# A change to a kernel

A Trainium2 kernel in Tile. Each change is traced through the code before it is run; then its result is given, and at the end why.

## The inputs

From the reference program:

~~~python
D_MODEL = 1024
BATCH = 1
SEQ = 256
DEPTH = 2
GRID_W = 64
CTX_LEN = 256
EPS = 1e-6
MLSTM_HEADS = 8
MLSTM_DQK = 64
MLSTM_DV = 64
MLSTM_CONV = 3
MLSTM_CHUNK = 64
DIFF_HEADS = 4
DIFF_DQK = 64
DIFF_DV = 128
ROPE_BASE = 10000.0
Q_BLOCK = 128
CONV_WIDTH = 31
D_FF = 2816
N_EXPERTS = 8
TOP_K = 2
D_FF_EXPERT = 2816
MOE_BLOCK = 128
MQK = MLSTM_HEADS * MLSTM_DQK
MV = MLSTM_HEADS * MLSTM_DV
MG = 4 * MLSTM_HEADS
DQK = DIFF_HEADS * 2 * DIFF_DQK
DVW = DIFF_HEADS * DIFF_DV
OFF_MQ = 0
OFF_MK = OFF_MQ + MQK
OFF_MV = OFF_MK + MQK
OFF_MO = OFF_MV + MV
OFF_MG = OFF_MO + MV
OFF_DQ = OFF_MG + MG
OFF_DK = OFF_DQ + DQK
OFF_DV = OFF_DK + DQK
IN0_WIDTH = OFF_DV + DVW
MIX0_WIDTH = MV + DVW
kernel_name = 'hybrid_mlstm_diffattn_conformer_moe_dit'
F32 = jnp.float32
~~~

The reference program's inputs, by name, type and shape:

~~~text
x: float32 [1, 256, 1024]
c: float32 [1, 1024]
ctx: float32 [1, 256, 1024]
c_ctx: float32 [1024]
l0_mod_w: float32 [1024, 6144]
l0_mod_b: float32 [6144]
l0_mix_pre_g: float32 [1024]
l0_mix_post_g: float32 [1024]
l0_w_in: float32 [1024, 3616]
l0_mlstm_gate_b: float32 [32]
l0_mlstm_conv_w: float32 [3, 1024]
l0_mlstm_norm_g: float32 [512]
l0_lambda_q1: float32 [64]
l0_lambda_k1: float32 [64]
l0_lambda_q2: float32 [64]
l0_lambda_k2: float32 [64]
l0_diff_norm_g: float32 [512]
l0_w_out: float32 [1024, 1024]
l0_ffn_pre_g: float32 [1024]
l0_ffn_post_g: float32 [1024]
l0_ffn_w1: float32 [1024, 2816]
l0_ffn_w3: float32 [1024, 2816]
l0_ffn_w2: float32 [2816, 1024]
l1_mod_w: float32 [1024, 6144]
l1_mod_b: float32 [6144]
l1_mix_pre_g: float32 [1024]
l1_mix_post_g: float32 [1024]
l1_conv_pw1_w: float32 [1024, 2048]
l1_conv_pw1_b: float32 [2048]
l1_conv_dw_w: float32 [31, 1024]
l1_conv_dw_b: float32 [1024]
l1_conv_ln_g: float32 [1024]
l1_conv_ln_b: float32 [1024]
l1_conv_pw2_w: float32 [1024, 1024]
l1_conv_pw2_b: float32 [1024]
l1_ffn_pre_g: float32 [1024]
l1_ffn_post_g: float32 [1024]
l1_router_w: float32 [1024, 8]
l1_moe_w1: float32 [8, 1024, 2816]
l1_moe_w3: float32 [8, 1024, 2816]
l1_moe_w2: float32 [8, 2816, 1024]
~~~

## The kernel

This version passes the check below. Parts that the changes do not touch are left out, as marked.

~~~python
import math
from contextlib import ExitStack
import numpy as np
import concourse.bass as bass
import concourse.tile as tile
from concourse import mybir
from concourse._compat import with_exitstack
F32 = mybir.dt.float32
F32R = mybir.dt.float32r
I32 = mybir.dt.int32
U32 = mybir.dt.uint32
AF = mybir.ActivationFunctionType
ALU = mybir.AluOpType
AX = mybir.AxisListType
P = 128
D = 1024
KT = D // P
T = 256
TT = T // P
S = 512
DFF = 2816
NE = 8
EPS = 1e-6
NEG = -1.0e30
LAM_INIT = 0.8 - 0.6 * math.exp(-0.3 * 0)
UW = 2048
HW = T + 32
NV = 2
# ... lines 29 to 45 left out
CST, CST_W = _const_layout()
CST_A = CST["cos"][0]
CST_B = CST["mask"][0]
def _constants():
    c = np.zeros((P, CST_W), np.float32)
    def put(n, a):
        o, w = CST[n]
        c[: a.shape[0], o : o + w] = a
# ... lines 54 to 59 left out
    inv = (f32(10000.0) ** (-np.arange(0, 32, 2, dtype=f32) / f32(32))).astype(f32)
# ... lines 61 to 87 left out
COL, COL_W = _col_layout()
def _columns(i):
    c = np.zeros((P, COL_W), np.float32)
    def put(n, a):
        o, w = COL[n]
        c[: a.shape[0], o : o + w] = a
    def v(a):
        a = np.asarray(a).reshape(-1)
        return a.reshape(-1, P).T
# ... lines 97 to 122 left out
    def add(key, a):
        idx[key] = len(us)
        us.append(np.asarray(a).reshape(P, -1))
    def wst(w, c0):
        return w[:, c0 : c0 + 256].reshape(KT, P, 2, P).transpose(1, 2, 0, 3)
    def wst8(w, c0):
        return w[:, c0 : c0 + 256].reshape(KT, P, 256).transpose(1, 0, 2)
    def tst(w, k0, c0, n=512):
        nk = UW // n
        return w[k0 * P : (k0 + nk) * P, c0 : c0 + n].reshape(nk, P, n).transpose(1, 0, 2)
# ... lines 133 to 183 left out
def build(ctx: ExitStack, tc: tile.TileContext, d, unit, dbg=None):
    nc = tc.nc
    dbg = dbg or (lambda *a: None)
    sb = ctx.enter_context(tc.tile_pool(name="sb", bufs=1))
    ps = ctx.enter_context(tc.tile_pool(name="ps", bufs=4, space=bass.MemoryType.PSUM))
    ctr = [0]
    def nm(s):
        ctr[0] += 1
        return f"{s}_{ctr[0]}"
# ... lines 193 to 195 left out
    RING = {"raw": 4, "whi": 4, "wlo": 4}
    pos_ = {"raw": 0, "whi": 0, "wlo": 0}
    def tl(shape, tag, dt=F32, bufs=1):
        pool = sb
        for n, tags in (("l0", L0), ("l1", L1)):
            if tag in tags:
                pool, bufs = pools[n], tags[tag]
        return pool.tile(shape, dt, tag=tag, name=nm(tag), bufs=RING.get(tag, bufs))
    HW_ = UW // 2
    def ring(tag, dt=F32, w=UW):
        n2 = L1[tag + "2"] if "l1" in pools else 0
        q = pos_[tag] % (RING[tag] + n2)
        pos_[tag] += 1
        return tl([P, w], tag if q < RING[tag] else tag + "2", dt)
    def open_pool(n):
        pools[n] = tc.tile_pool(name=n, bufs=1)
        guard = pools[n]
        pools[n] = guard.__enter__()
        return guard
    def pm(tag="mm"):
        return ps.tile([P, 512], F32, tag=tag, name=nm(tag))
    V, A, G, PE = nc.vector, nc.scalar, nc.gpsimd, nc.tensor
    def mm(out, lhsT, rhs, start, stop):
        PE.matmul(out, lhsT, rhs, start=start, stop=stop)
    def f(ap):
        return ap.bitcast(F32)
    guard = open_pool("l0")
    xt = tl([P, TT, D], "x")
# ... lines 224 to 233 left out
    def late_loads():
        nc.sync.dma_start(cst2, d["cst"][:, CST_A:CST_B])
        nc.sync.dma_start(mask0, d["cst"][:, CST_B:])
    def K(n, a=0, b=None):
        o, w = CST[n]
        src, o = (cst, o) if o < CST_A else (cst2, o - CST_A)
        return src[:, o + a : o + (w if b is None else b)]
    def C(n, a=0, b=None):
        o, w = COL[n]
        return col[:, o + a : o + (w if b is None else b)]
    ident = K("ident")
# ... lines 245 to 249 left out
    room = []
    def raw(key, src=None):
        src = d["w"][unit[key]] if src is None else src
        tag = room.pop(0) if room else "raw"
        if tag == "xn":
            t = [tl([P, HW_], tag, bufs=2) for _ in range(2)]
            for q in range(2):
                nc.sync.dma_start(t[q], src[:, HW_ * q : HW_ * q + HW_])
            return t
        t = ring("raw") if tag == "raw" else tl([P, UW], tag)
        nc.sync.dma_start(t, src)
        return t[:, :HW_], t[:, HW_:]
    pre = {}
    def split(key, tag=None):
        if key in pre:
            return pre.pop(key)
        return halves(raw(key), tag)
    def ready(*keys):
        for k in keys:
            pre[k] = split(k)
    def half(r, q, room=None):
        cq = slice(HW_ * q, HW_ * q + HW_)
        rq = r[q]
        if room is None:
            hi = ring("whi", F32R, HW_)
            lo = ring("wlo", F32R, HW_)
        else:
            hi, lo = (t[:, cq] for t in room)
        A.copy(hi, rq)
        V.tensor_tensor(lo, rq, f(hi), ALU.subtract)
        return hi, lo
    def halves(r, tag=None):
        room = None if tag is None else [tl([P, UW], tag, F32R) for _ in range(2)]
        return [half(r, q, room) for q in range(2)]
    class Ahead:
        def __init__(self, keys):
            self.todo = [(k, q) for k in keys for q in range(2)]
            self.have = {}
        def step(self, n=1):
            for k, q in self.todo[:n]:
                if (k, q) in self.have:
                    continue
                if q == 0:
                    self.r = raw(k)
                self.have[k, q] = half(self.r, q)
            del self.todo[:n]
        def get(self, k, q):
            while (k, q) not in self.have:
                self.step()
            return self.have.pop((k, q))
    def by_k(half, n):
        return [t.rearrange("p (k c) -> p k c", k=n) for t in half]
    def hilo(src, hi, lo):
        A.copy(hi, src)
        V.tensor_tensor(lo, src, f(hi), ALU.subtract)
# ... lines 305 to 307 left out
    def modulation_input():
        A.activation(sct, C("c", 0, 16), AF.Tanh, scale=0.5)
        V.tensor_scalar(sct, sct, 1.0, 0.5, ALU.add, ALU.mult)
        V.tensor_tensor(sc, sct, C("c", 0, 16), ALU.mult)
        V.tensor_copy(scb[:, :, 0:16], sc[:, 0:8].unsqueeze(2).to_broadcast([P, KT, 16]))
        V.tensor_copy(scb[:, :, 16:32], sc[:, 8:16].unsqueeze(2).to_broadcast([P, KT, 16]))
    modc = [tl([P, 48], "modc0"), tl([P, 48], "modc1")]
    ugain = tl([P, 2, KT], "ugain")
    ushift = tl([P, 2, KT], "ushift")
    def mod_finish(l, g, pr, bank="aux"):
        rt = tl([P, 512], "cv", bufs=2)
        A.copy(rt, pr)
        pt = pm(bank)
        for b in range(4):
            PE.transpose(pt[:, P * b : P * b + P], rt[:, P * b : P * b + P], ident)
        v = pt.rearrange("p (b c i) -> p b c i", b=4, c=4)
        w = slice(16 * g, 16 * g + 16)
        mb = C("modb%d" % l)[:, w].rearrange("p (c b) -> p b c", b=4)
        V.tensor_tensor(modc[l][:, w].rearrange("p (c b) -> p b c", b=4), v[:, :, :, 0], mb, ALU.add)
    def mod_first(k, r):
        pr = pm("aux")
        for q in range(2):
            for c in range(4):
                kk = 2 * c + q
                mm(pr[32 * c : 32 * c + 32, :T], scb[:, kk, :], r[c // 2][:, T * (kk % 4) : T * (kk % 4) + T], q == 0, q == 1)
        rt = tl([P, T], "v32", bufs=2)
        A.copy(rt, pr[:, :T])
        return k, rt
    def mod_second(k, rt):
        pt = pm("aux")
        for s in range(2):
            mm(pt[:, 2 * s : 2 * s + 2], rt[:, P * s : P * s + P], K("msel"), True, True)
        b = C("modb0")
        V.tensor_scalar(ushift[:, :, k], pt[:, 0:2], b[:, k : k + 1], None, ALU.add)
        V.tensor_scalar(ugain[:, :, k], pt[:, 2:4], b[:, 8 + k : 9 + k], 1.0, ALU.add, ALU.add)
        V.tensor_scalar(ugain[:, :, k], ugain[:, :, k], C("g00", k, k + 1), None, ALU.mult)
    def mod_steps(l, g):
        pr = pm("mm")
        for k in range(KT):
            r = raw(("mod", l, g, k))
            for c in range(4):
                mm(pr[32 * c : 32 * c + 32, :], scb[:, k, :], r[c // 2][:, 512 * (c % 2) : 512 * (c % 2) + 512], k == 0, k == KT - 1)
            if k < KT - 1:
                yield
        mod_finish(l, g, pr)
        yield
    def mod_steps_v(l, g):
        acc = [tl([P, UW // 2], "xn", bufs=2) for _ in range(2)]
# ... lines 356 to 371 left out
    def fill(n=1000):
        while background and n > 0:
            if next(background[0], 0) == 0:
                background.pop(0)
            else:
                n -= 1
    def gain(g, scale):
        t = tl([P, 8], nm("gain"))
        V.scalar_tensor_tensor(t, scale, 1.0, g, ALU.add, ALU.mult)
        return t
    def rowb(colv, tag="gp"):
        t = tl([P, D], tag)
        for h in range(2):
            p_ = pm("aux")
            for k in range(4):
                PE.transpose(p_[:, P * k : P * k + P], colv[:, 4 * h + k : 4 * h + k + 1].to_broadcast([P, P]), ident)
            A.copy(t[:, 512 * h : 512 * h + 512], p_)
        return t
    def split_k(t):
        return [t[:, k, :] for k in range(t.shape[1])]
    def rstd_tok(ss, n, width):
        m = tl([P, n], nm("ms"))
        V.tensor_scalar(m, ss, 1.0 / width, EPS, ALU.mult, ALU.add)
        r = tl([P, n], nm("rs"))
        G.tensor_tensor(r, m, mhalf[:, :n], ALU.pow)
        return r
    def normed(src, t):
        ss = tl([P, 3], nm("ss"))
        for c in range(2):
            jk = tl([P, 512], "cvt", mybir.dt.bfloat16, bufs=2)
            A.activation(jk, src[:, t, 512 * c : 512 * c + 512], AF.Square, accum_out=ss[:, c : c + 1])
        V.tensor_tensor(ss[:, 2:3], ss[:, 0:1], ss[:, 1:2], ALU.add)
        r = rstd_tok(ss[:, 2:3], 1, D)
        xs = tl([P, D], "xn", bufs=2)
        for c in range(2):
            cs = slice(512 * c, 512 * c + 512)
            V.tensor_scalar(xs[:, cs], src[:, t, cs], r, None, ALU.mult)
        return xs
    def turn(xs, evac):
        for kp in range(KT // 2):
            pt = pm("aux")
            for j in range(2):
                for t in range(TT):
                    kk = P * (2 * kp + j)
                    PE.transpose(pt[:, T * j + P * t : T * j + P * t + P], xs[t][:, kk : kk + P], ident)
            evac(kp, pt)
    def turn_norm(src, evac):
        turn([normed(src, t) for t in range(TT)], evac)
    def affine(kp, src, gcol, scol, hi2, lo2, keep=None):
        v = tl([P, 2, T], "cv", bufs=2) if keep is None else keep[:, 2 * kp : 2 * kp + 2, :]
        for j in range(2):
            k = 2 * kp + j
            A.activation(v[:, j], src[:, j], AF.Identity, bias=scol[:, k : k + 1], scale=gcol[:, k : k + 1])
        V.tensor_copy(hi2, v)
        V.tensor_tensor(lo2, v, f(hi2), ALU.subtract)
    def prenorm(src, gcol, scol, hi, lo, keep=None):
        def evac(kp, pt):
            k2 = slice(2 * kp, 2 * kp + 2)
            affine(kp, pt.rearrange("p (j t) -> p j t", j=2), gcol, scol, hi[:, k2], lo[:, k2], keep)
        turn_norm(src, evac)
    def postnorm(ys, gp):
        for t in range(TT):
            ss = tl([P, 3], nm("ss"))
            w = tl([P, D], "xn", bufs=2)
            for c in range(2):
                cs = slice(512 * c, 512 * c + 512)
                jk = tl([P, 512], "cvt", mybir.dt.bfloat16, bufs=2)
                A.activation(jk, ys[t][c], AF.Square, accum_out=ss[:, c : c + 1])
                V.tensor_tensor(w[:, cs], ys[t][c], gp[:, cs], ALU.mult)
            V.tensor_tensor(ss[:, 2:3], ss[:, 0:1], ss[:, 1:2], ALU.add)
            r = rstd_tok(ss[:, 2:3], 1, D)
            for c in range(2):
                cs = slice(512 * c, 512 * c + 512)
                V.scalar_tensor_tensor(xt[:, t, cs], w[:, cs], r, xt[:, t, cs], ALU.mult, ALU.add)
    def rms_part(src, o):
        jk = tl([P, 512], "cvt", mybir.dt.bfloat16, bufs=2)
        A.activation(jk, src, AF.Square, scale=D**-0.5, accum_out=o)
    def rms_inv(ss):
        m = tl([P, 1], nm("ms"))
        V.tensor_scalar(m, ss[:, 0:1], ss[:, 1:2], EPS, ALU.add, ALU.add)
        r = tl([P, 1], nm("rs"))
        G.tensor_tensor(r, m, mhalf[:, :1], ALU.pow)
        return r
    class Norms:
        def __init__(self, ys, gp):
            self.ys, self.gp = ys, gp
            self.w = [tl([P, D], "xn", bufs=2) for _ in range(TT)]
            self.sy, self.sx = ([tl([P, 2], nm("ss")) for _ in range(TT)] for _ in range(2))
        def part(self, src, o):
            jk = tl([P, 512], "cvt", mybir.dt.bfloat16, bufs=2)
            A.activation(jk, src, AF.Square, scale=D**-0.5, accum_out=o)
        def inv(self, ss):
            m = tl([P, 1], nm("ms"))
            V.tensor_scalar(m, ss[:, 0:1], ss[:, 1:2], EPS, ALU.add, ALU.add)
            r = tl([P, 1], nm("rs"))
            G.tensor_tensor(r, m, mhalf[:, :1], ALU.pow)
            return r
        def y(self, t, c):
            self.part(self.ys[t][c], self.sy[t][:, c : c + 1])
            cs = slice(512 * c, 512 * c + 512)
            V.tensor_tensor(self.w[t][:, cs], self.ys[t][c], self.gp[:, cs], ALU.mult)
        def x(self, t):
            r = self.inv(self.sy[t])
            for c in range(2):
                cs = slice(512 * c, 512 * c + 512)
                V.scalar_tensor_tensor(xt[:, t, cs], self.w[t][:, cs], r, xt[:, t, cs], ALU.mult, ALU.add)
                self.part(xt[:, t, cs], self.sx[t][:, c : c + 1])
        def over(self, t, r):
            xs = tl([P, D], "xn", bufs=2)
            V.tensor_scalar(xs[:, :512], xt[:, t, :512], r, None, ALU.mult)
            A.mul(xs[:, 512:], xt[:, t, 512:], r)
            return xs
    def turned(src):
        out = []
        for b in range(2):
            pt = pm("aux")
            for k in range(4):
                kk = P * (4 * b + k)
                PE.transpose(pt[:, P * k : P * k + P], src[:, kk : kk + P], ident)
            out.append(pt.rearrange("p (k t) -> p k t", k=4))
        return out
    def fence_after(*ins):
        fence = ExitStack()
        for i in ins:
            fence.enter_context(tc.issue_after(i.ins))
        return fence
    def boundary(ys, gp, evac, lo_part):
        N = Norms(ys, gp)
        N.y(0, 0)
        N.y(0, 1)
        N.x(0)
        r = N.inv(N.sx[0])
        N.y(1, 0)
        xs0 = N.over(0, r)
        N.y(1, 1)
        b0 = turned(xs0)
        e0 = evac(0, 0, b0[0])
        N.x(1)
        r = N.inv(N.sx[1])
        lo_part(0, 0, e0)
        e1 = evac(0, 1, b0[1])
        b1 = turned(N.over(1, r))
        e0 = evac(1, 0, b1[0])
        lo_part(1, 0, e0)
        e2 = evac(1, 1, b1[1])
        lo_part(0, 1, e1)
        return fence_after(*lo_part(1, 1, e2))
    def modulate(gcol, scol, hi, lo):
        def evac(t, b, pt):
            v = tl([P, 4, P], "cv", bufs=2)
            for j in range(4):
                k = 4 * b + j
                i = A.activation(v[:, j], pt[:, j], AF.Identity, bias=scol[:, k : k + 1], scale=gcol[:, k : k + 1])
            return v, i
        def lo_part(t, b, v):
            for h in range(2):
                o = (slice(None), slice(4 * b + 2 * h, 4 * b + 2 * h + 2), slice(P * t, P * t + P))
                vh = v[0][:, 2 * h : 2 * h + 2]
                V.tensor_copy(hi[o], vh)
                i = V.tensor_tensor(lo[o], vh, f(hi)[o], ALU.subtract)
            return v[1], i
        return evac, lo_part
    ET = mybir.EngineType
    def in_order(*engines):
        return tc.manual_schedule(engines=set(engines or (ET.PE, ET.DVE, ET.Activation)))
    xT = [tl([P, KT, T], "W8") for _ in range(2)]
    def keep_x(z):
        return lambda kp, pt: V.tensor_copy(xT[z][:, 2 * kp : 2 * kp + 2, :], pt.rearrange("p (j t) -> p j t", j=2))
    uh2 = [tl([P, 4, S], "U8", F32R) for _ in range(2)]
    ul2 = [tl([P, 4, S], t, F32R) for t in ("U8", "W8")]
    uh = [uh2[k // 4][:, k % 4, :] for k in range(KT)]
    ul = [ul2[k // 4][:, k % 4, :] for k in range(KT)]
    def modulated(z, kp):
        k2, tz = slice(2 * kp % 4, 2 * kp % 4 + 2), slice(T * z, T * z + T)
        affine(kp, xT[z][:, 2 * kp : 2 * kp + 2, :], ugain[:, z], ushift[:, z], uh2[kp // 2][:, k2, tz], ul2[kp // 2][:, k2, tz])
    vc_ = tl([P, 24, 66], "W8")
# ... lines 548 to 553 left out
    def tstat_half(pv, half, kk0, ts):
        h, l = by_k(half, 2)
        for t in ts:
            ts_ = slice(P * t, P * t + P)
            for k in range(2):
                kk = kk0 + k
                mm(pv[t], uh[kk][:, ts_], h[:, k], kk == 0, False)
                mm(pv[t], uh[kk][:, ts_], l[:, k], False, False)
                mm(pv[t], ul[kk][:, ts_], h[:, k], False, kk == KT - 1)
# ... lines 563 to 579 left out
    W = halves(rv)
# ... lines 581 to 622 left out
    def wstat(half, out, n0, n1):
        h, l = by_k(half, KT)
        for k in range(KT):
            mm(out, h[:, k], uh[k][:, n0:n1], k == 0, False)
            mm(out, h[:, k], ul[k][:, n0:n1], False, False)
            mm(out, l[:, k], uh[k][:, n0:n1], False, k == KT - 1)
    qq = tl([P, 2, 4, T], "W8")
    qT, dqT = qq[:, 0], qq[:, 1]
    for j2 in range(2):
        W = split(("q", j2))
# ... lines 633 to 664 left out
    IG = tl([8, 2, S], "pT", bufs=2)
    LF = tl([8, 2, S], "pT", bufs=2)
# ... lines 667 to 672 left out
    A.activation(r8a, r8a, AF.Exp, scale=-1.0)
    A.activation(r8a, r8a, AF.Ln, bias=onec[:8])
    V.scalar_tensor_tensor(LF, LF, 0.0, r8a, ALU.min, ALU.subtract)
    def rev(ap):
        return bass.AP(tensor=ap.tensor, offset=ap.offset + ap.shape[1] - 1, ap=[list(ap.ap[0]), [-1, ap.shape[1]]])
    BC = r8b
# ... lines 679 to 685 left out
    CS = r8a
# ... lines 687 to 696 left out
    MR = tl([8, 2, T], "cv", bufs=2)
    for dr in range(2):
        src, dst = CS[:, dr, 0:T], MR[:, dr, :]
# ... lines 700 to 702 left out
    EM = tl([8, 2, T], "cv", bufs=2)
    V.tensor_tensor(EM, BC[:, :, 0:T], MR, ALU.add)
    A.activation(EM, EM, AF.Exp, scale=-1.0)
# ... lines 706 to 709 left out
    WI = tl([8, 2, T], "cvt", bufs=2)
# ... lines 711 to 731 left out
    for j2 in range(2):
        W = split(("k", j2))
# ... lines 734 to 748 left out
    def tstat4(key, evac):
        pv = [pm("mm") for _ in range(4)]
        for j in range(2):
            W = split((key, j))
            fill(1)
            for q in range(2):
                tstat_half(pv, W[q], 4 * j + 2 * q, range(4))
        for t in range(4):
            evac(t, pv[t])
# ... lines 758 to 776 left out
    def rope(src, dst):
        a = tl([P, T], "cvt", bufs=2)
        b = tl([P, T], "cvt", bufs=2)
        V.tensor_tensor(a, src, K("cos"), ALU.mult)
        V.stream_shuffle(b, src, [(i + 16) % 32 for i in range(32)])
        V.tensor_tensor(b, b, K("sin"), ALU.mult)
        V.tensor_tensor(dst, a, b, ALU.add)
    for j2 in range(2):
        W = split(("dq", j2))
# ... lines 786 to 794 left out
    for j2 in range(2):
        W = split(("dk", j2))
# ... lines 797 to 808 left out
    for j2 in range(2):
        W = split(("o", j2))
# ... lines 811 to 821 left out
    BLK = ([(0, 0), (0, 1), (1, 0)], [(0, 1), (1, 0), (1, 1)])
# ... lines 823 to 825 left out
    def state_query(i):
        pw = pm("aux")
        sel = selp[:, P * i : P * i + P]
        mm(pw, sel, WIh, True, False)
        mm(pw, sel, WIl, False, True)
        V.tensor_tensor(qw[:, i], pw.rearrange("p (r t) -> p r t", r=2), qT[:, i, :].unsqueeze(1).to_broadcast([P, 2, T]), ALU.mult)
# ... lines 832 to 887 left out
    def head_norm_t(src, r):
        c = src.shape[2]
        w = tl([P, TT, P], "v32", bufs=2)
        V.tensor_tensor(w.rearrange("p t (c e) -> p t c e", c=c), src, r.unsqueeze(3).to_broadcast([P, TT, c, P // c]), ALU.mult)
        pt = pm("aux")
        for t in range(TT):
            PE.transpose(pt[:, P * t : P * t + P], w[:, t, :], ident)
        return pt[:, :T]
    def pair_rstd(i):
        m = tl([P, TT, 2], nm("pm"))
        V.tensor_scalar(m, ssm[:, :, 2 * i : 2 * i + 2], 1.0 / 64, EPS, ALU.mult, ALU.add)
        r = tl([P, TT, 2], nm("pr"))
        G.tensor_tensor(r, m, mhalf[:, 0:4].rearrange("p (t c) -> p t c", t=TT), ALU.pow)
        return r
    def pair_out(i, r):
        pt = head_norm_t(hm[:, :, 2 * i : 2 * i + 2, :], r)
        v = tl([P, T], "v32", bufs=2)
        V.tensor_tensor(v, pt, sgo[:, i, :], ALU.mult)
        hilo(v, mh[:, i, :], ml[:, i, :])
# ... lines 907 to 937 left out
    def diff_b(h, t):
        e = ess.pop((h, t))
        if t == 0:
            pTs[h] = tl([P, 4, T], "pT", bufs=2)
        pt = pm("aux")
        for kt in range(4):
            PE.transpose(pt[:, P * kt : P * kt + P], e[:, P * kt : P * kt + P], ident)
        A.copy(pTs[h][:, :, P * t : P * t + P], pt.rearrange("p (k t) -> p k t", k=4))
# ... lines 946 to 959 left out
    def diff_out(h):
        pt = head_norm_t(*dif.pop(h))
        g = dng8[:, h : h + 1]
        A.mul(mh[:, 4 + h, :], pt, g)
        V.scalar_tensor_tensor(ml[:, 4 + h, :], pt, g, f(mh)[:, 4 + h, :], ALU.mult, ALU.subtract)
# ... lines 965 to 998 left out
    def tstat2(keys, hT, lT, tag, then, extra=None):
        ys = [[None, None], [None, None]]
        for c in range(2):
            for t in range(TT):
                ys[t][c] = pm("aux")
        def part(c, t, kk, h, l):
            ts_ = slice(P * t, P * t + P)
            mm(ys[t][c], hT[:, kk, ts_], h, kk == 0 and extra is None, False)
            mm(ys[t][c], hT[:, kk, ts_], l, False, False)
            mm(ys[t][c], lT[:, kk, ts_], h, False, kk == KT - 1)
# ... lines 1009 to 1013 left out
        for j in range(2):
            W = [split(keys + (0, j)), split(keys + (1, j), tag)]
# ... lines 1016 to 1030 left out
    def gprow(m, a, pcol):
        t = tl([P, 8], nm("gpc"))
        V.tensor_tensor(t, m[:, a : a + 8], pcol, ALU.mult)
        return rowb(t)
    gp = gprow(m0, 16, C("p00"))
    ys = tstat2(("wout",), mh, ml, "W8", [("f1", 0), ("f3", 0)])
# ... lines 1037 to 1046 left out
    gp = gprow(m0, 40, C("p01"))
    ys = [[pm("aux") for _ in range(2)] for _ in range(TT)]
    def ffn_a(jj):
        pp = []
        for n in ("f1", "f3"):
            W = split((n, jj))
# ... lines 1053 to 1062 left out
    def ffn_b(jj, k, t, c, hhl, W):
        hh, hl = hhl[:, 0], hhl[:, 1]
        h, l = W[k]
        ts_, cs = slice(P * t, P * t + P), slice(512 * c, 512 * c + 512)
        a, z = jj == 0 and k == 0, jj == 10 and k == 1
        mm(ys[t][c], hh[:, k, ts_], h[:, cs], a, False)
        mm(ys[t][c], hh[:, k, ts_], l[:, cs], False, False)
        mm(ys[t][c], hl[:, k, ts_], h[:, cs], False, z)
    prev = None
    for jj in range(11):
# ... lines 1073 to 1076 left out
        if prev is not None and jj < 10:
            W = split(("f2", jj - 1))
# ... lines 1079 to 1092 left out
    m1 = modc[1]
# ... lines 1094 to 1107 left out
    def conv_shift(k):
        hd = hdram.tile([P, HW], F32, tag="hd", name=nm("hd"), bufs=4)
        nc.sync.dma_start(hd, hp[k])
        x4 = x4s[k % 3]
        for j in range(4):
            nc.sync.dma_start(x4[32 * j : 32 * j + 32], hd[:, j : j + HW - 4].rearrange("(c p) t -> p c t", c=4))
    def conv(k):
        w4 = w4s[k // 2][k % 2].rearrange("p (b c) -> p b c", c=32)
        x4 = x4s[k % 3]
        pk = pm("mm")
        for q in range(8):
            for c in range(4):
                mm(pk[32 * c : 32 * c + 32, :T], w4[:, 8 * c + q, :], x4[:, c, 4 * q : 4 * q + T], q == 0, q == 7)
        convolved(k, pk[:, :T], C("dwb", k, k + 1))
    def conv_v(k):
        o, w = cvo[:, k, :], C("dwv", 31 * k, 31 * k + 31)
        V.tensor_scalar(o, hp[k][:, 0:T], w[:, 0:1], C("dwb", k, k + 1), ALU.mult, ALU.add)
        for j in range(1, 31):
            yield
            V.scalar_tensor_tensor(o, hp[k][:, j : j + T], w[:, j : j + 1], o, ALU.mult, ALU.add)
        convolved(k, o, None)
        yield
    on = tl([P, P], "on")
# ... lines 1131 to 1134 left out
    def sums(n, k):
        q = tl([P, T], "v32", bufs=2)
        A.activation(q, cvo[:, k, :], AF.Square)
        for g, src in ((n % 2, cvo[:, k, :]), (2 + n % 2, q)):
            mm(psum_[32 * g : 32 * g + 32, :T], one[:, :32], src, n < 2, n >= KT - 2)
# ... lines 1140 to 1162 left out
    def drain(n=0):
        while len(pend) > n:
            sums(*pend.pop(0))
    hdram = ctx.enter_context(tc.tile_pool(name="hdram", bufs=1, space=bass.MemoryType.DRAM))
    def glu(jj, pp):
        for j in range(2):
            k = 2 * jj + j
            s = tl([P, 512], "cv", bufs=2)[:, :T]
            A.activation(s, pp[1][:, T * j : T * j + T], AF.Tanh, bias=b2[:, 8 + k : 9 + k], scale=0.5)
            A.activation(s, s, AF.Copy, bias=0.5, scale=0.5)
            V.scalar_tensor_tensor(hp[k][:, 15 : 15 + T], pp[0][:, T * j : T * j + T], C("pw1b", k, k + 1), s, ALU.add, ALU.mult)
            if k < NV:
                background.append(conv_v(k))
# ... lines 1176 to 1221 left out
    gp = gprow(m1, 16, C("p10"))
# ... lines 1223 to 1236 left out
    for q in (1, 0):
        for t in range(TT):
            j = TT * q + t
            PE.transpose(prs[:, P * j : P * j + P], rc[:, q, t : t + 1].to_broadcast([P, P]), ident)
    order.__exit__(None, None, None)
    sh = tl([P, KT, T], "B8", F32R, bufs=6)
    sl = tl([P, KT, T], "B8", F32R, bufs=6)
    for k in range(KT):
        v = tl([P, T], "v32", bufs=2)
        V.tensor_tensor(v, cvo[:, k, :], prs[:, T : 2 * T], ALU.mult)
        V.tensor_tensor(v, v, prs[:, 0:T], ALU.subtract)
        A.activation(v, v, AF.Silu, bias=C("lnb", k, k + 1), scale=C("lng", k, k + 1))
        hilo(v, sh[:, k, :], sl[:, k, :])
    def addb(acc, c):
        for k in range(4):
            j = 4 * c + k
            mm(acc[:, P * k : P * k + P], C("pw2b", j, j + 1).to_broadcast([P, P]), ident, k == 0, False)
    gmoe, smoe = gain(C("g11"), m1[:, 32:40]), m1[:, 24:32]
    rw = tl([P, KT, NE], "rwg")
    V.tensor_tensor(rw, C("rw").rearrange("p (k e) -> p k e", k=KT), gmoe.unsqueeze(2).to_broadcast([P, KT, NE]), ALU.mult)
    pl = pm("mm")
    for k in range(KT):
        mm(pl[:, :NE], smoe[:, k : k + 1].to_broadcast([P, P]), C("rw", NE * k, NE * k + NE), k == 0, k == KT - 1)
    lb = tl([P, NE], "lb")
    V.tensor_copy(lb, pl[:, :NE])
    with in_order(ET.PE):
        ys = tstat2(("pw2",), sh, sl, "B8", [("m1", 0, 0, 0), ("m3", 0, 0, 0), ("m1", 0, 0, 1)], extra=addb)
    room += ["raw"] * 6 + ["B8"] * 3 + ["xn"] + (["raw"] * 6 + ["B8"] * 2) * 33
    xT_ = tl([P, KT, T], "B8")
    tkh = tl([P, TT, D], "B8", F32R)
    tkl = tl([P, TT, D], "B8", F32R)
    lg = tl([P, TT, NE], "lg")
    s0 = tl([P, TT, NE], "s0")
    sel = tl([P, TT, NE], "sel")
    gt = tl([P, TT, NE], "gt")
    pos = tl([P, TT, NE], "pos")
    mx8 = tl([P, TT, 8], "mx8")
    ix8 = tl([P, TT, 8], "ix8", U32)
# ... lines 1275 to 1277 left out
    def copied(t, banks, engs):
        for b in range(2):
            engs[b](xT_[:, 4 * b : 4 * b + 4, P * t : P * t + P], banks[b])
    def logits(t):
        for k in range(KT):
            mm(plg[t][:, :NE], xT_[:, k, P * t : P * t + P], rw[:, k], k == 0, k == KT - 1)
    def top2(t, r):
        l, m, i = lg[:, t], mx8[:, t], ix8[:, t]
        V.scalar_tensor_tensor(l, plg[t][:, :NE], r, lb, ALU.mult, ALU.add)
        V.max(m, l)
        V.max_index(i, m, l)
        V.tensor_copy(ixf[:, t], i[:, 0:2])
        V.tensor_scalar(s0[:, t], K("iota8"), ixf[:, t, 0:1], None, ALU.is_equal)
        V.scalar_tensor_tensor(sel[:, t], K("iota8"), ixf[:, t, 1:2], s0[:, t], ALU.is_equal, ALU.add)
    def parts(t, c, xs):
        cs = slice(512 * c, 512 * c + 512)
        hilo(xs[:, cs], tkh[:, t, cs], tkl[:, t, cs])
    def slots(t):
        pp = pm("mm")
        mm(pp[:, :NE], K("tri"), sel[:, t], True, t == 0)
        if t:
            mm(pp[:, :NE], one, sel[:, 0], False, True)
        V.tensor_copy(pos[:, t], pp[:, :NE])
    def onehot(dst, iota_eq, selc):
        V.tensor_scalar(dst, K("iota"), iota_eq, selc, ALU.is_equal, ALU.mult)
    def gather(Os, hdst, ldst, w_, hi_copy=A.copy, kps=range(KT // 2)):
        for kp in kps:
            p_ = pm("aux")
            for j in range(2):
                ks = P * (2 * kp + j)
                for t in range(TT):
                    for n, src in enumerate((tkh, tkl)):
                        mm(p_[:, w_ * j : w_ * j + w_], src[:, t, ks : ks + P], Os[t], t + n == 0, t + n == 2)
            v = tl([P, 2, T], "cvt", bufs=2)[:, :, :w_]
            for j in range(2):
                k = 2 * kp + j
                i = A.activation(v[:, j], p_[:, w_ * j : w_ * j + w_], AF.Identity, bias=smoe[:, k : k + 1], scale=gmoe[:, k : k + 1])
            h = hdst[:, 2 * kp : 2 * kp + 2, :w_]
            hi_copy(h, v)
            i2 = V.tensor_tensor(ldst[:, 2 * kp : 2 * kp + 2, :w_], v, f(h), ALU.subtract)
        return i, i2
    def pair_onehot(e, O, t):
        for e2 in range(2):
            onehot(O[:, t, e2, :], pos[:, t, e + e2 : e + e2 + 1], sel[:, t, e + e2 : e + e2 + 1])
    def pair_gather(O, hi_copy=A.copy, kps=range(4)):
        return gather([O[:, t] for t in range(TT)], gTh, gTl, T, hi_copy, kps)
    with in_order():
        N = Norms(ys, gp)
# ... lines 1326 to 1328 left out
        N.x(0)
        r0 = N.inv(N.sx[0])
        b0 = turned(xt[:, 0])
        copied(0, b0, (A.copy, V.tensor_copy))
        logits(0)
        N.y(1, 1)
        xs0 = N.over(0, r0)
        N.x(1)
        r1 = N.inv(N.sx[1])
        b1 = turned(xt[:, 1])
        top2(0, r0)
        copied(1, b1, (V.tensor_copy, A.copy))
        logits(1)
        parts(0, 0, xs0)
        parts(0, 1, xs0)
        slots(0)
        O = O0 = tl([P, TT, 2, P], "oh", F32R)
        pair_onehot(0, O, 0)
        xs1 = N.over(1, r1)
        parts(1, 0, xs1)
        top2(1, r1)
        slots(1)
        pair_onehot(0, O, 1)
        parts(1, 1, xs1)
        gTh = tl([P, KT, T], "B8", F32R)
        gTl = tl([P, KT, T], "B8", F32R)
        i2 = pair_gather(O, V.tensor_copy, range(2))
    fence = fence_after(*i2)
    dbg("x2", xt)
    acc = None
    class Expert:
        def __init__(self, load, gTh, gTl, ss_, OTe, gcol, first):
            self.load, self.gTh, self.gTl, self.ss_ = load, gTh, gTl, ss_
            self.OTe, self.gcol, self.first = OTe, gcol, first
            self.s, self.hhl, self.yp = {}, {}, None
        def up(self, j, mid={}):
            w_ = 512 if j < 5 else 256
            pp = [pm("mm") for _ in range(2)]
            for h in range(2 if j < 5 else 1):
                for n in range(2):
                    W = self.load(("m1", "m3")[n], j, h)
                    if (h, n) in mid:
                        mid[h, n]()
                    nk = UW // w_
                    o = pp[n][:, :w_]
                    for k in range(nk):
                        kk = nk * h + k
                        hv, lv_ = by_k(W[k // (nk // 2)], nk // 2)
                        q = k % (nk // 2)
                        mm(o, self.gTh[:, kk, self.ss_], hv[:, q], kk == 0, False)
                        mm(o, self.gTh[:, kk, self.ss_], lv_[:, q], False, False)
                        mm(o, self.gTl[:, kk, self.ss_], hv[:, q], False, kk == KT - 1)
            s = tl([P, 512], "cv", bufs=2)
            A.activation(s[:, :w_], pp[0][:, :w_], AF.Silu)
            V.tensor_tensor(s[:, :w_], s[:, :w_], pp[1][:, :w_], ALU.mult)
            self.s[j] = s
        def turn(self, j):
            nf = 4 if j < 5 else 2
            s = self.s.pop(j)
            pt = pm("aux")
            for q in range(nf):
                PE.transpose(pt[:, P * q : P * q + P], s[:, P * q : P * q + P], ident)
            hhl = tl([P, 2, 4, P], "pT", F32R, bufs=2)
            hilo(pt[:, : nf * P].rearrange("p (k s) -> p k s", k=nf), hhl[:, 0, :nf], hhl[:, 1, :nf])
            self.hhl[j] = hhl
        def down(self, j):
            if self.yp is None:
                self.yp = [pm("aux") for _ in range(2)]
            hhl = self.hhl.pop(j)
            hh, hl = hhl[:, 0], hhl[:, 1]
            for h in range(2 if j < 5 else 1):
                W = self.load("m2", j, h)
                for k in range(2):
                    hv, lv_ = W[k]
                    q = 2 * h + k
                    for c in range(2):
                        cs = slice(512 * c, 512 * c + 512)
                        a, z = j == 0 and q == 0, j == 5 and q == 1
                        mm(self.yp[c], hh[:, q, :], hv[:, cs], a, False)
                        mm(self.yp[c], hh[:, q, :], lv_[:, cs], False, False)
                        mm(self.yp[c], hl[:, q, :], hv[:, cs], False, z)
        def combine(self):
            nonlocal acc
            if acc is None:
                acc = tl([P, TT, D], "B8")
            yh = tl([P, D], "xn", F32R, bufs=2)
            yl = tl([P, D], "xn", F32R, bufs=2)
            for c in range(2):
                cs = slice(512 * c, 512 * c + 512)
                hilo(self.yp[c], yh[:, cs], yl[:, cs])
            for t in range(TT):
                for c in range(2):
                    cs = slice(512 * c, 512 * c + 512)
                    p_ = pm("aux")
                    mm(p_, self.OTe[:, P * t : P * t + P], yh[:, cs], True, False)
                    mm(p_, self.OTe[:, P * t : P * t + P], yl[:, cs], False, True)
                    if self.first:
                        V.tensor_scalar(acc[:, t, cs], p_, self.gcol(t), None, ALU.mult)
                    else:
                        V.scalar_tensor_tensor(acc[:, t, cs], p_, self.gcol(t), acc[:, t, cs], ALU.mult, ALU.add)
    def gates():
        V.tensor_tensor(gg[:, :, 1], mx8[:, :, 1], mx8[:, :, 0], ALU.subtract)
        A.activation(gg[:, :, 1], gg[:, :, 1], AF.Exp)
        V.tensor_scalar(gg[:, :, 0], gg[:, :, 1], 1.0, None, ALU.add)
        V.reciprocal(gg[:, :, 0], gg[:, :, 0])
        V.tensor_tensor(gg[:, :, 1], gg[:, :, 1], gg[:, :, 0], ALU.mult)
        s1 = tl([P, TT, NE], "s1")
        V.tensor_tensor(s1, sel, s0, ALU.subtract)
        for t in range(TT):
            V.tensor_scalar(gt[:, t, :], s0[:, t, :], gg[:, t, 0:1], None, ALU.mult)
            V.scalar_tensor_tensor(gt[:, t, :], s1[:, t, :], gg[:, t, 1:2], gt[:, t, :], ALU.mult, ALU.add)
        pcnt = pm("mm")
        for t in range(TT):
            mm(pcnt[:, 0:8], one, sel[:, t, :], t == 0, t == TT - 1)
        cmax = tl([P, 1], "cmax")
        V.tensor_reduce(cmax, pcnt[:, 0:8], AX.X, ALU.max)
        cmi = tl([P, 1], "cmi", I32)
        V.tensor_copy(cmi, cmax)
        return cmi
    dbg("gt", gt)
    dbg("pos", pos)
    dbg("sel", sel)
    def pair(e):
        if e:
            O = tl([P, TT, 2, P], "oh", F32R)
            for t in range(TT):
                pair_onehot(e, O, t)
        else:
            O = O0
        OT = tl([P, 2, T], "oht", F32R)
        def turn_sel():
            pt = pm("aux")
            for e2 in range(2):
                for t in range(TT):
                    q = T * e2 + P * t
                    PE.transpose(pt[:, q : q + P], f(O)[:, t, e2, :], ident)
            A.copy(OT, pt.rearrange("p (e t) -> p e t", e=2))
        late[:] = [turn_sel, lambda: pair_gather(O)]
        return [
            Expert(
                lambda n, j, h, e=e + e2: split((n, e, j, h)),
                gTh, gTl, slice(P * e2, P * e2 + P), OT[:, e2, :],
                lambda t, e=e + e2: gt[:, t, e : e + 1], e + e2 == 0,
            )
            for e2 in range(2)
        ]
    late = []
    ex = pair(0)
    steps = [(e, j) for e in range(NE) for j in range(6)]
    for i, (e, j) in enumerate(steps):
        if i:
            e0, j0 = steps[i - 1]
            mid = {((1, 0) if j < 5 else (0, 1)): lambda: ex[e0].turn(j0)}
        else:
            mid = {(0, 1): lambda: pair_gather(O0, V.tensor_copy, range(2, 4))}
        ex[e].up(j, mid)
        if i == 0:
            late[0]()
            fence.close()
            cmi = gates()
            gp = gprow(m1, 40, C("p11"))
        if e % 2 == 1 and e + 1 < NE:
            if j == 3:
                ex += pair(e + 1)
                late[0]()
            if j == 5:
                late[1]()
        if i:
            ex[e0].down(j0)
            if j0 == 5:
                ex[e0].combine()
    ex[-1].turn(5)
    ex[-1].down(5)
    ex[-1].combine()
    over = nc.values_load(cmi[0:1, 0:1], min_val=0, max_val=T)
    with tc.If(over > P):
        with tc.For_i(0, NE, 1) as e:
            colv = tl([P, 3, TT], "ovc")
            for n, src in enumerate((pos, sel, gt)):
                V.tensor_copy(colv[:, n, :], src[:, :, bass.ds(e, 1)].rearrange("p t o -> p (t o)"))
            V.tensor_scalar(colv[:, 0, :], colv[:, 0, :], float(-P), None, ALU.add)
            O2 = tl([P, TT, P], "cv", F32R, bufs=2)
            OT2 = tl([P, T], "cvt", F32R, bufs=2)
            pt = pm("aux")
            for t in range(TT):
                onehot(O2[:, t, :], colv[:, 0, t : t + 1], colv[:, 1, t : t + 1])
                PE.transpose(pt[:, P * t : P * t + P], f(O2)[:, t, :], ident)
            A.copy(OT2, pt[:, :T])
            g2h = tl([P, KT, P], "B8", F32R, bufs=4)
            g2l = tl([P, KT, P], "B8", F32R, bufs=4)
            gather([O2[:, t, :] for t in range(TT)], g2h, g2l, P)
            nu = unit[("m1", 1, 0, 0)] - unit[("m1", 0, 0, 0)]
            def load(n, j, h):
                u = unit[(n, 0, j, h)]
                return halves(raw(None, d["w"][bass.ds(e * nu + u, 1)].rearrange("o p c -> p (o c)")))
            x2 = Expert(load, g2h, g2l, slice(0, P), OT2, lambda t: colv[:, 2, t : t + 1], False)
            for j in range(6):
                x2.up(j)
                x2.turn(j)
                x2.down(j)
            x2.combine()
    dbg("acc", acc)
    postnorm([[acc[:, t, 512 * c : 512 * c + 512] for c in range(2)] for t in range(TT)], gp)
    nc.sync.dma_start(d["out"].rearrange("(t p) d -> p t d", p=P), xt)
    guard.__exit__(None, None, None)
def arrays_of(inputs):
    inputs = {k: np.asarray(v) for k, v in inputs.items()}
    us, idx = _weights(inputs)
    w = np.empty((len(us), P, UW), np.float32)
    for n, u in enumerate(us):
        w[n] = u
    wg = inputs["l0_w_in"][:, 2048:2080].reshape(KT, P, 32).transpose(1, 0, 2)
    return {
        "x": np.ascontiguousarray(inputs["x"].reshape(T, D)),
        "ctx": np.ascontiguousarray(inputs["ctx"].reshape(T, D)),
        "cols": _columns(inputs),
        "cst": _constants(),
        "wg": np.ascontiguousarray(wg),
        "w": w,
    }, idx
def kernel(**inputs):
    import concourse.bacc as bacc
    from concourse.bass_utils import run_bass_kernel_spmd
    arrays, idx = arrays_of(inputs)
    nc = bacc.Bacc("TRN2", target_bir_lowering=False, num_devices=1)
    d = {k: nc.dram_tensor(k, a.shape, mybir.dt.from_np(a.dtype), kind="ExternalInput").ap() for k, a in arrays.items()}
    d["out"] = nc.dram_tensor("out", (T, D), F32, kind="ExternalOutput").ap()
    with tile.TileContext(nc) as tc:
        build(tc, d, idx)
    r = run_bass_kernel_spmd(nc, [arrays], core_ids=[0])
    return r.results[0]["out"].reshape(1, T, D)
~~~

## The check

Each version is built for the chip and then run in the instruction-level simulator with its race detector on. The run must end, and the outputs must be finite and agree with the reference within bounds. A version can fail by a data race, a semaphore race, a deadlock, NaN or inf, wrong values, a read of memory that it has not written, or a refusal by the build. The simulator fills memory that was never written with NaN and refuses most reads of bytes that still belong to an earlier tile. Tile gives a tile its slot at its first write; tiles of one tag take their slots in the order in which the code first writes them, while other ready work may be reordered; a deadlock over slots is found when the kernel is built.

## Change 1, to the kernel above

~~~diff
--- before.py
+++ after.py
@@ -1472,6 +1472,34 @@
             )
             for e2 in range(2)
         ]
+    def overflow():
+        over = nc.values_load(cmi[0:1, 0:1], min_val=0, max_val=T)
+        with tc.If(over > P):
+            with tc.For_i(0, NE, 1) as e:
+                colv = tl([P, 3, TT], "ovc")
+                for n, src in enumerate((pos, sel, gt)):
+                    V.tensor_copy(colv[:, n, :], src[:, :, bass.ds(e, 1)].rearrange("p t o -> p (t o)"))
+                V.tensor_scalar(colv[:, 0, :], colv[:, 0, :], float(-P), None, ALU.add)
+                O2 = tl([P, TT, P], "cv", F32R, bufs=2)
+                OT2 = tl([P, T], "cvt", F32R, bufs=2)
+                pt = pm("aux")
+                for t in range(TT):
+                    onehot(O2[:, t, :], colv[:, 0, t : t + 1], colv[:, 1, t : t + 1])
+                    PE.transpose(pt[:, P * t : P * t + P], f(O2)[:, t, :], ident)
+                A.copy(OT2, pt[:, :T])
+                g2h = tl([P, KT, P], "B8", F32R, bufs=4)
+                g2l = tl([P, KT, P], "B8", F32R, bufs=4)
+                gather([O2[:, t, :] for t in range(TT)], g2h, g2l, P)
+                nu = unit[("m1", 1, 0, 0)] - unit[("m1", 0, 0, 0)]
+                def load(n, j, h):
+                    u = unit[(n, 0, j, h)]
+                    return halves(raw(None, d["w"][bass.ds(e * nu + u, 1)].rearrange("o p c -> p (o c)")))
+                x2 = Expert(load, g2h, g2l, slice(0, P), OT2, lambda t: colv[:, 2, t : t + 1], False)
+                for j in range(6):
+                    x2.up(j)
+                    x2.turn(j)
+                    x2.down(j)
+                x2.combine()
     late = []
     ex = pair(0)
     steps = [(e, j) for e in range(NE) for j in range(6)]
@@ -1493,6 +1521,10 @@
                 late[0]()
             if j == 5:
                 late[1]()
+        if i == len(steps) - 1:
+            last = {k: raw(k) for k in (("m2", e, 4, 0), ("m2", e, 4, 1), ("m2", e, 5, 0))}
+            overflow()
+            ex[e].load = lambda *k: halves(last[k[0], e, k[1], k[2]])
         if i:
             ex[e0].down(j0)
             if j0 == 5:
@@ -1500,33 +1532,6 @@
     ex[-1].turn(5)
     ex[-1].down(5)
     ex[-1].combine()
-    over = nc.values_load(cmi[0:1, 0:1], min_val=0, max_val=T)
-    with tc.If(over > P):
-        with tc.For_i(0, NE, 1) as e:
-            colv = tl([P, 3, TT], "ovc")
-            for n, src in enumerate((pos, sel, gt)):
-                V.tensor_copy(colv[:, n, :], src[:, :, bass.ds(e, 1)].rearrange("p t o -> p (t o)"))
-            V.tensor_scalar(colv[:, 0, :], colv[:, 0, :], float(-P), None, ALU.add)
-            O2 = tl([P, TT, P], "cv", F32R, bufs=2)
-            OT2 = tl([P, T], "cvt", F32R, bufs=2)
-            pt = pm("aux")
-            for t in range(TT):
-                onehot(O2[:, t, :], colv[:, 0, t : t + 1], colv[:, 1, t : t + 1])
-                PE.transpose(pt[:, P * t : P * t + P], f(O2)[:, t, :], ident)
-            A.copy(OT2, pt[:, :T])
-            g2h = tl([P, KT, P], "B8", F32R, bufs=4)
-            g2l = tl([P, KT, P], "B8", F32R, bufs=4)
-            gather([O2[:, t, :] for t in range(TT)], g2h, g2l, P)
-            nu = unit[("m1", 1, 0, 0)] - unit[("m1", 0, 0, 0)]
-            def load(n, j, h):
-                u = unit[(n, 0, j, h)]
-                return halves(raw(None, d["w"][bass.ds(e * nu + u, 1)].rearrange("o p c -> p (o c)")))
-            x2 = Expert(load, g2h, g2l, slice(0, P), OT2, lambda t: colv[:, 2, t : t + 1], False)
-            for j in range(6):
-                x2.up(j)
-                x2.turn(j)
-                x2.down(j)
-            x2.combine()
     dbg("acc", acc)
     postnorm([[acc[:, t, 512 * c : 512 * c + 512] for c in range(2)] for t in range(TT)], gp)
     nc.sync.dma_start(d["out"].rearrange("(t p) d -> p t d", p=P), xt)
~~~

### Trace

1. The hunks in order.
- Hunk 1 wraps the overflow block, text unchanged, in `overflow()`. It touches `cmi`, `pos`, `sel`, `gt`, `acc`, SBUF tags "ovc", "cv", "cvt", "pT", "xn", "B8", the rings "raw", "whi", "wlo", and PSUM tags "mm" and "aux".
- Hunk 2, at `i == len(steps) - 1`: three `raw` loads into `last`, the call `overflow()`, and a new `ex[e].load`. It sits after `ex[e].up(j, mid)` and before `ex[e0].down(j0)`.
- Hunk 3 removes the block from its place after `ex[-1].combine()`.

2. Position of the call. `steps` has 8 × 6 = 48 entries. i = 0 is (0, 0), i = 23 is (3, 5), i = 47 is (7, 5). At i = 47, `e0, j0 = steps[46]` = (7, 4). With j = 5, `mid` has the key (0, 1), so `ex[7].turn(4)` runs inside `up(5)` at h = 0, n = 1. The test `e + 1 < NE` is false for e = 7, so no pair or gather is issued. The new code order is `up(5)` with `turn(4)`, three loads, the If block, `down(4)`, `turn(5)`, `down(5)`, `combine()`.

3. Names in `overflow()`. Is `cmi` bound in time? `cmi = gates()` runs at i = 0 in the scope of `build`, and the closure reads it at i = 47. The `e` of `tc.For_i(0, NE, 1) as e` is now local to `overflow`, so the outer `e` stays 7 for `ex[e].load = ...`. `acc` was first written in `ex[0].combine()` at i = 6, under `if self.first`. Inside the block `x2.combine()` reads `acc` with first False. At that point it holds experts 0 to 6, and expert 7 is added later. Only the order of the additions changes. `pos`, `sel` and `gt` are all written by the end of i = 0.

4. The new `load`. `down` calls `self.load("m2", j, h)`, so k = ("m2", j, h) and the key is ("m2", 7, j, h). `down(4)` runs h = 0, 1 and asks for ("m2", 7, 4, 0) and ("m2", 7, 4, 1). `down(5)` runs h = 0 only and asks for ("m2", 7, 5, 0). These are the three keys of `last`. The lambda reads `e` late, but e is 7 in the last iteration and stays 7 after the loop. `halves` returns a list of two (hi, lo) pairs, as `split` did, which suits `hv, lv_ = W[k]`. The keys and shapes agree.

5. PSUM tag "aux": which tiles live across the block? The pool is `tc.tile_pool(name="ps", bufs=4, ...)` and `pm` allocates [P, 512] F32, one 2 KiB bank each. "aux" therefore has 4 slots and "mm" has 4, together all 8 banks. In `down`, `self.yp = [pm("aux") for _ in range(2)]` is made for expert 7 at `down(0)`, i = 43, and first written there by `mm(self.yp[c], hh[:, q, :], hv[:, cs], a, False)` with a true. Its last reader is `hilo(self.yp[c], yh[:, cs], yl[:, cs])` in `ex[-1].combine()`, which now stands after the If block. Tile schedules an If block as one unit, with nothing from outside interleaved. These two slots cannot be released while the block runs, which leaves 2 "aux" slots for the body. Before the change all 4 were free there, since `ex[-1].combine()` came first.

6. "aux" demand inside the body, by hand, with 2 slots.
- `pt = pm("aux")` for the one-hot transposes takes a slot and is released after `A.copy(OT2, pt[:, :T])`.
- `gather`, kp = 0 to 3: each `p_` is released after its two activations, and two slots rotate.
- j = 0: `x2.up(0)` uses "mm" only. `x2.turn(0)` takes `pt` and releases it after `hilo`.
- `x2.down(0)`: `x2.yp[0]` and `x2.yp[1]` are both first written at h = 0, k = 0, c = 0 and 1. Live now are `ex[7].yp[0]`, `ex[7].yp[1]`, `x2.yp[0]` and `x2.yp[1]`, which is 4 of 4.
- j = 1: `x2.turn(1)` calls `pt = pm("aux")`, and its first `PE.transpose` needs a fifth slot.

Can any of the four be released? `x2.yp` is released after `x2.combine()`. That needs the matmul with `z` at j = 5, which follows `x2.down(1)`, which reads `hhl[1]`, written by the `hilo` from this same `pt`. `ex[7].yp` is released after the block ends. Tiles of one tag are first written in code order, so `turn(1)` cannot take its slot ahead of `x2.down(0)`. Even with all turns moved early, `p_ = pm("aux")` in `x2.combine()` would find room only after `x2.yp` is read, and "pT" has too few slots to hold six `hhl`. The waits form a cycle: `pt` needs a slot, the slot needs `x2.combine()`, and that needs `pt`.

7. Does the branch have to be taken? The body is traced and given slots when the kernel is built, whatever `over` turns out to be at run time. A deadlock over slots is found at the build, so the value of `cmi` does not matter to step 6.

8. SBUF tags with the same pattern.
- "cv": `ex[7].s[5]` is written in `up(5)` and read in `turn(5)` after the block, holding one of `bufs=2`. Inside, `O2` takes the other and is released after `gather`; each `s` then uses that slot in turn. One slot is enough.
- "pT": `hhl[4]` from `turn(4)` is held until `down(4)`. The body's `hhl[j]` is released in `x2.down(j)` before `turn(j + 1)` writes, so one spare slot serves.
- `tl` may replace `bufs` from `L1`, which is defined in lines left out, so the counts for these two rest on the printed `bufs=2`.

9. The three held raw units. `raw` takes its tag from `room.pop(0)`, and `ring` cycles through `RING["raw"]` = 4 slots plus `L1["raw2"]`. The tiles in `last` are read only after the block. The body loads 5 × 6 + 3 = 33 units, so it runs with up to three fewer slots across "raw", "raw2" and "B8". "B8" also holds `acc`, `g2h` and `g2l`. The position in `room` depends on calls in `tstat2` that are left out, and the count is not formed. Three of four "raw" slots held would still leave one to rotate through.

10. "mm": the `pp` of `up(5)` are read by the Silu and the multiply before the block, so all 4 slots are open to the body. No new operand type or engine appears, and no tile shape grows. The moved block had no explicit waits; its data order on `acc` follows from Tile's tracking.

11. Weighing. Names, keys and values in steps 3 and 4 hold. The finding is step 6: `ex[7].yp` keeps two "aux" banks across the If block, `x2.yp` takes the other two, and `x2.turn(1)` has no slot on any schedule. This rests on printed lines only. A shortage in "B8" or the raw ring is possible and would be of the same kind. The build is expected to stop on a slot deadlock before any simulation.

Verdict before the run: it deadlocks (chance of passing: 3 in 100).

### Result

The version deadlocked.

~~~text
DeadlockException: Deadlock detected!
Tile cv_2728_12952 (needed by I-12934, BassTileConditionalBlock from kernel.py::1477) is waiting for a slot of tag 'cv' of pool 'sb' (bufs=2); only 1 of that tag's slots is held (by cv_2723_12911), but this control-flow block can't start until as many are free as its body uses.
If the tiles on a line above must be live at the same time, raise bufs= for their tag or give some of them another tag.
  line 1561, in kernel: with tile.TileContext(nc) as tc:
~~~

## Trying a fix

The message, whole as printed, says that the If block needs as many free "cv" slots as its body uses. Counting `nm` calls back from `O2`, `cv_2728`, past `colv` and the three `last` loads gives `cv_2723`, the `s[5]` of `ex[7].up(5)`, which `turn(5)` reads only after the block. Step 8 held one free slot to be enough, but the body's `O2` and `s` use both. The placement of `overflow()` set this off. The same rule catches `hhl[4]` in "pT", `yp` in "aux" (step 6), and likely the three held units. A repair must leave the block only tiles in tags that its body does not use. So `down(4)` goes ahead, `s[5]` takes the dead "oh", the last unit "xn", and the body uses "mm" and "B8" instead of "aux" and "xn".

~~~diff
--- before.py
+++ after.py
@@ -213,5 +213,7 @@
         pools[n] = guard.__enter__()
         return guard
+    banks = {}
     def pm(tag="mm"):
+        tag = banks.get(tag, tag)
         return ps.tile([P, 512], F32, tag=tag, name=nm(tag))
     V, A, G, PE = nc.vector, nc.scalar, nc.gpsimd, nc.tensor
@@ -1362,5 +1364,5 @@
             self.OTe, self.gcol, self.first = OTe, gcol, first
             self.s, self.hhl, self.yp = {}, {}, None
-        def up(self, j, mid={}):
+        def up(self, j, mid={}, held=False):
             w_ = 512 if j < 5 else 256
             pp = [pm("mm") for _ in range(2)]
@@ -1379,5 +1381,5 @@
                         mm(o, self.gTh[:, kk, self.ss_], lv_[:, q], False, False)
                         mm(o, self.gTl[:, kk, self.ss_], hv[:, q], False, kk == KT - 1)
-            s = tl([P, 512], "cv", bufs=2)
+            s = tl([P, 512], "oh") if held else tl([P, 512], "cv", bufs=2)
             A.activation(s[:, :w_], pp[0][:, :w_], AF.Silu)
             V.tensor_tensor(s[:, :w_], s[:, :w_], pp[1][:, :w_], ALU.mult)
@@ -1412,6 +1414,7 @@
             if acc is None:
                 acc = tl([P, TT, D], "B8")
-            yh = tl([P, D], "xn", F32R, bufs=2)
-            yl = tl([P, D], "xn", F32R, bufs=2)
+            ytag = "B8" if banks else "xn"
+            yh = tl([P, D], ytag, F32R, bufs=2)
+            yl = tl([P, D], ytag, F32R, bufs=2)
             for c in range(2):
                 cs = slice(512 * c, 512 * c + 512)
@@ -1474,4 +1477,5 @@
         ]
     def overflow():
+        banks["aux"] = "mm"
         over = nc.values_load(cmi[0:1, 0:1], min_val=0, max_val=T)
         with tc.If(over > P):
@@ -1501,4 +1505,5 @@
                     x2.down(j)
                 x2.combine()
+        banks.clear()
     late = []
     ex = pair(0)
@@ -1510,5 +1515,5 @@
         else:
             mid = {(0, 1): lambda: pair_gather(O0, V.tensor_copy, range(2, 4))}
-        ex[e].up(j, mid)
+        ex[e].up(j, mid, i == len(steps) - 1)
         if i == 0:
             late[0]()
@@ -1522,12 +1527,13 @@
             if j == 5:
                 late[1]()
-        if i == len(steps) - 1:
-            last = {k: raw(k) for k in (("m2", e, 4, 0), ("m2", e, 4, 1), ("m2", e, 5, 0))}
-            overflow()
-            ex[e].load = lambda *k: halves(last[k[0], e, k[1], k[2]])
         if i:
             ex[e0].down(j0)
             if j0 == 5:
                 ex[e0].combine()
+        if i == len(steps) - 1:
+            room.insert(0, "xn")
+            last = {k: raw(k) for k in (("m2", e, 5, 0),)}
+            overflow()
+            ex[e].load = lambda *k: halves(last[k[0], e, k[1], k[2]])
     ex[-1].turn(5)
     ex[-1].down(5)
~~~

Across the block stay only `s[5]` in "oh", the last unit in "xn" and `ex[7].yp` in "aux", and the body uses none of these tags. Its "mm" demand peaks at four: `x2.yp` two and `pp` two. `yh` and `yl` follow the last reads of `g2h` and `g2l` in "B8". The risks are the hidden slot counts of "B8" and "oh", and how the build counts a body's slots. Chance of passing: 73 in 100.

The patched version passed the check.

The run confirms that the block now gets its slots and that the values agree; the patched version was not run on a chip. The patch cures the fault for the check. It gives up part of the change: `down(4)` and its two units come before the block, so `last` holds one unit, not three. The "aux", "pT" and "xn" moves were not tested apart. That the three held units would block rested on left-out lines. Two sentences of the try go too far. `acc` also stays live across the block, in "B8", a tag that the body uses, and the OT tile of `ex[7]` stays in "oht". So a repair need not keep every held tile out of the body's tags.

## Why change 1 failed

The rule comes from the message: where the body uses none of the tiles that hold slots of a tag, a control-flow block starts only when as many slots of that tag are free as its body uses. For "cv" that number was both slots, since one held slot was enough to stop the block, although `O2` and the `s` tiles could have followed one another in a single slot. Before the change, the block followed `turn(5)`, `down(5)` and `combine()` of the last expert, which left no `s`, `hhl` or `yp` of that expert live across it.

On a chip. The build stops while the instructions are being ordered, so no program exists and nothing reaches a chip.

The trace in hindsight. The verdict was right, but from a cause other than the reported one. Step 6 decided it: `ex[7].yp` and `x2.yp` fill four "aux" slots and `x2.turn(1)` needs a fifth. The count holds on the printed lines, and the patched version avoids it through "mm", but no message reports it and no run tested it alone. Step 8 saw `s[5]` held across the block, then closed falsely: "One slot is enough." The block needs both "cv" slots free at its start. Its "pT" closure, "one spare slot serves", and step 9's "would still leave one to rotate through" use the same rotation argument, which the message rejects for "cv"; neither was tested alone. Step 8's counts rested on left-out `L1`; the message settles `bufs=2` for "cv". Step 9 rested on left-out lines and stays open.

To carry over. When a `tc.If` or `tc.For_i` block is moved earlier, list every tile written before it and read after it that the body itself does not use, tag by tag, and check that the slots these leave cover what the body uses of that tag. One spare slot to rotate through did not admit the block here.
